# Adaptive-norm transformer block with attention, retention and gated convolution feed-forward

A Trainium2 kernel in Tile, and a series of changes to it. Each change is traced through the code, then its result is given.

The kernel computes the modulation vector from w_ada in paced generators, with the multiplies on the vector engine, while the tensor engine runs the projections from the normalised and transposed input. Most weights and activations are split into a float32r high part and a low part, and three products accumulate in PSUM. Working tiles come from pools whose tags have fixed slot counts: 46 for "u", 9 for "raw", 6 for "t" and 8 for the PSUM banks "ps". A Side object interleaves the attention, retention and feed-forward generators with the large matmul blocks. Data dependencies and slot releases, tracked by the framework, order the engines.

## The inputs

The reference program's inputs, by name, type and shape:

~~~text
x: float32 [1, 256, 2048]
c: float32 [1, 2048]
w_ada: float32 [1, 2048, 12288]
b_ada: float32 [1, 12288]
norm1_g: float32 [1, 2048]
w_in: float32 [1, 2048, 13312]
q_norm_g: float32 [1, 128]
k_norm_g: float32 [1, 128]
rel_bias: float32 [32, 8]
ret_norm_g: float32 [1, 2048]
w_attn_br: float32 [1, 1024, 2048]
w_ret_br: float32 [1, 2048, 2048]
w_o: float32 [1, 2048, 2048]
norm2_g: float32 [1, 2048]
w_up: float32 [1, 2048, 11264]
conv_w: float32 [1, 3, 11264]
conv_b: float32 [1, 11264]
w_down: float32 [1, 5632, 2048]
~~~

## The kernel

This version passes the check below.

~~~python
import math
from contextlib import ExitStack
import numpy as np
import concourse.bass as bass
import concourse.tile as tile
from concourse import mybir
from concourse.masks import make_identity
from concourse._compat import with_exitstack
F32 = mybir.dt.float32
F32R = mybir.dt.float32r
AF = mybir.ActivationFunctionType
ALU = mybir.AluOpType
AX = mybir.AxisListType
P = 128
D = 2048
S = 256
KC = D // P
HEADS = 8
FFN = 5632
FT = FFN // P
NADA = 6 * D // P
EPS = 1e-6
NG = 6
NB = 512
STEPS = ((0, 3), (3, 6), (6, 11))
K2 = STEPS[-1][1]
PLAIN = 2
ADA_FIRST = 0.75
ADA_RATE = 0.46
ADA_LAST = 0.38
SIDE_AHEAD = 150
FH = FT // 2
MASKED = -1e30
C_BADA = 0
C_G1 = C_BADA + NADA
C_G2 = C_G1 + KC
C_GR = C_G2 + KC
C_CW = C_GR + KC
C_CB = C_CW + 2 * FT * 3
C_GQ = C_CB + 2 * FT
C_GK = C_GQ + 1
N_SMALL = C_GK + 1
class Side:
    def __init__(self, tc, width):
        self.tc = tc
        self.width, self.active, self.queue = width, [], []
        self.paced, self.rate, self.due = None, 0.0, 0.0
    def add(self, gen):
        self.queue.append(gen)
    def pace(self, gen, rate):
        self.paced, self.rate, self.due = gen, rate, 0.0
    def until(self, done):
        while self.paced is not None and not done():
            if next(self.paced, self) is self:
                self.paced = None
    def pump(self, n=1.0):
        while len(self.active) < self.width and self.queue:
            self.active.append([self.queue.pop(0), 0])
        for e in list(self.active):
            e[1] -= n
            if e[1] <= 0:
                with self.tc.high_priority(offset=SIDE_AHEAD):
                    e[1] = next(e[0], None)
                if e[1] is None:
                    self.active.remove(e)
        self.due += self.rate * n
        while self.paced is not None and self.due >= 1:
            self.due -= 1
            next(self.paced, None)
    def drain(self):
        while self.active or self.queue:
            self.pump()
@with_exitstack
def block_kernel(ctx, tc, a, out):
    nc = tc.nc
    cpool = ctx.enter_context(tc.tile_pool(name="cpool", bufs=1))
    upool = ctx.enter_context(tc.tile_pool(name="upool", bufs=46))
    wpool = ctx.enter_context(tc.tile_pool(name="wpool", bufs=4))
    tpool = ctx.enter_context(tc.tile_pool(name="tpool", bufs=6))
    spool = ctx.enter_context(tc.tile_pool(name="spool", bufs=12))
    psum = ctx.enter_context(tc.tile_pool(name="psum", bufs=8, space=bass.MemoryType.PSUM))
    dpool = ctx.enter_context(tc.tile_pool(name="dpool", bufs=1, space=bass.MemoryType.DRAM))
    side = Side(tc, 2)
    def unit(name, dt=F32, shape=(P, 2, S)):
        return upool.tile(list(shape), dt, tag="u", name=name)
    def tmp(name, shape=(P, S), dt=F32):
        return tpool.tile(list(shape), dt, tag="t", name=name)
    def small(name, w):
        return spool.tile([P, w], F32, tag="s", name=name)
    def bank(name):
        return psum.tile([P, 512], F32, tag="ps", name=name)
    c4 = tmp("c4", (4, 512))
    nc.sync.dma_start(c4, a["c"].rearrange("o (p n) -> (o p) n", p=4))
    sm = cpool.tile([P, N_SMALL], F32, name="sm")
    nc.scalar.dma_start(sm[:, :C_CW], a["small"][:, :C_CW])
    x2 = cpool.tile([P, 2, D], F32, tag="x", name="x2")
    for t in range(2):
        for q in range(2):
            nc.sync.dma_start(x2[:, t, q * 1024:(q + 1) * 1024], a["x"][t, :, q * 1024:(q + 1) * 1024])
    ident = cpool.tile([P, P], F32, name="ident")
    make_identity(nc, ident)
    eps = cpool.tile([P, 1], F32, name="eps")
    nc.vector.memset(eps, EPS)
    parts = cpool.tile([P, NADA, 2], F32, name="parts")
    mod = cpool.tile([P, NADA], F32, name="mod")
    for j0 in (KC, 4 * KC):
        nc.gpsimd.tensor_scalar_add(sm[:, C_BADA + j0:C_BADA + j0 + KC], sm[:, C_BADA + j0:C_BADA + j0 + KC], 1.0)
    def split(hi, lo, src):
        nc.scalar.copy(hi, src)
        nc.vector.tensor_tensor(lo, src, hi.bitcast(F32), op=ALU.subtract)
    def row_selectors(name, rows, first, n):
        t = tmp(name, (rows, n, P), F32R)
        nc.scalar.copy(t, ident[:rows, first:first + n].unsqueeze(2).to_broadcast([rows, n, P]))
        return t
    warm = small("warm", 1)
    nc.scalar.activation(warm, eps, AF.Silu)
    crow = cpool.tile([P, D], F32, name="crow")
    sel4 = row_selectors("sel4", 4, 0, 4)
    c4h = tmp("c4h", (4, 512), F32R)
    c4l = tmp("c4l", (4, 512), F32R)
    split(c4h, c4l, c4)
    for q in range(4):
        ps = bank(f"c_{q}")
        nc.tensor.matmul(ps, sel4[:, q], c4h, start=True, stop=False)
        nc.tensor.matmul(ps, sel4[:, q], c4l, start=False, stop=True)
        nc.scalar.activation(crow[:, q * 512:(q + 1) * 512], ps, AF.Silu)
    def chunk(dram, c0, w):
        return dram[c0 * P:(c0 + w) * P].rearrange("(p c) -> p c", p=P)
    def load(src, w, name):
        raw = wpool.tile([P, 1024], F32, tag="raw", name=f"raw_{name}", bufs=9)
        nc.sync.dma_start(raw[:, :w], src)
        return raw
    def load_split(src, w, name):
        raw = load(src, w, name)
        hi = wpool.tile([P, 1024], F32R, tag="hi", name=f"hi_{name}")
        lo = wpool.tile([P, 1024], F32R, tag="lo", name=f"lo_{name}")
        split(hi[:, :w], lo[:, :w], raw[:, :w])
        return hi, lo
    def ada(jt):
        for h in range(2):
            t = wpool.tile([P, 1024], F32, tag="raw", name=f"ada_{jt}_{h}", bufs=9)
            nc.sync.dma_start(t, a["w_ada"][jt, h])
            tc.keep_in_program_order(nc.vector.scalar_tensor_tensor(
                t, t, 1.0, crow[:, h * 1024:(h + 1) * 1024], op0=ALU.mult, op1=ALU.mult,
                accum_out=parts[:, jt, h:h + 1]))
            yield
    def mods_of(eng, j0, n):
        m = mod[:, j0:j0 + n]
        eng.tensor_tensor(m, parts[:, j0:j0 + n, 0], parts[:, j0:j0 + n, 1], op=ALU.add)
        eng.tensor_tensor(m, m, sm[:, C_BADA + j0:C_BADA + j0 + n], op=ALU.add)
    def tok(act, part, t):
        return act[part][:, t * P:(t + 1) * P]
    def row_chunk(ps, hi, lo, acts, k0, n, m):
        def one(t, k, part, w, first, last):
            nc.tensor.matmul(ps[t], tok(acts[k0 + k], part, t), w[:, k * NB:(k + 1) * NB], start=first, stop=last)
        order = []
        if k0 + m == n:
            for t in range(2):
                order += [(t, k, part, hi) for k in range(m) for part in range(2)] + [(t, k, 0, lo) for k in range(m)]
        else:
            order += [(t, k, part, hi) for k in range(m) for t in range(2) for part in range(2)]
            order += [(t, k, 0, lo) for k in range(m) for t in range(2)]
        for i, (t, k, part, w) in enumerate(order):
            left = [o for o in order[i + 1:] if o[0] == t]
            one(t, k, part, w, k0 + k == 0 and part == 0 and w is hi, k0 + m == n and not left)
    def row_block(dram, acts, name):
        ps = [bank(f"{name}_{t}") for t in range(2)]
        n = len(acts)
        for k0 in range(0, n, 2):
            m = min(2, n - k0)
            hi, lo = load_split(chunk(dram, k0 * NB, m * NB), m * NB, f"{name}_{k0}")
            row_chunk(ps, hi, lo, acts, k0, n, m)
            side.pump(m / 2)
        return ps
    def rstd_of(dst, src, scale):
        nc.scalar.activation(dst, src, AF.Sqrt, bias=eps[:dst.shape[0]], scale=scale)
        nc.vector.reciprocal(dst, dst)
    ssq0 = small("ssq0", 8)
    for t in range(2):
        for q in range(4):
            sq = tmp(f"sq1_{t}_{q}", (P, NB))
            xq = x2[:, t, q * NB:(q + 1) * NB]
            at = ssq0[:, 4 * t + q:4 * t + q + 1]
            if t == 0:
                nc.scalar.activation(sq, xq, AF.Square, accum_out=at)
            else:
                nc.vector.scalar_tensor_tensor(sq, xq, 1.0, xq, op0=ALU.mult, op1=ALU.mult, accum_out=at)
    nc.scalar.activation(warm, crow[:, D - 1:], AF.Sqrt, bias=eps, scale=0.0)
    h1 = []
    turned = []
    plain = unit("h1_plain")
    mod6 = mod.rearrange("p (i k) -> p i k", k=KC)
    parts6 = parts.rearrange("p (i k) h -> p i k h", k=KC)
    bada6 = sm[:, C_BADA:C_BADA + NADA].rearrange("p (i k) -> p i k", k=KC)
    def norm_tile(k):
        m = mod6[:, 0:2, k]
        pin = tc.keep_in_program_order
        pin(nc.vector.tensor_tensor(m, parts6[:, 0:2, k, 0], parts6[:, 0:2, k, 1], op=ALU.add))
        pin(nc.vector.tensor_tensor(m, m, bada6[:, 0:2, k], op=ALU.add))
        scale = mod6[:, 1, k:k + 1]
        pin(nc.vector.tensor_tensor(scale, scale, sm[:, C_G1 + k:C_G1 + k + 1], op=ALU.mult))
        t = plain[:, k] if k < PLAIN else tmp(f"ht_{k}")
        nc.scalar.activation(t, turned[k // 2][:, k % 2 * S:(k % 2 + 1) * S], AF.Identity,
                             bias=mod6[:, 0, k:k + 1], scale=mod6[:, 1, k:k + 1])
        h = unit(f"h1_{k}", F32R)
        split(h[:, 0], h[:, 1], t)
        return h[:, 0], h[:, 1]
    def modulated():
        for k in range(KC):
            yield from ada(KC + k)
            yield from ada(k)
            h1.append(norm_tile(k))
            if k in (5, 9):
                turn_x(k // 4 + 1)
    side.pace(modulated(), ADA_FIRST)
    for _ in range(2):
        next(side.paced)
    rstd = small("rstd", 2)
    nc.vector.tensor_reduce(rstd, ssq0.rearrange("p (t n) -> p t n", n=4), axis=AX.X, op=ALU.add)
    rstd_of(rstd, rstd, 1.0 / D)
    def turn_x(q):
        xs = []
        for t in range(2):
            xs.append(tmp(f"xn1_{q}_{t}", (P, NB)))
            nc.scalar.activation(xs[t], x2[:, t, q * NB:(q + 1) * NB], AF.Copy, scale=rstd[:, t:t + 1])
        for i in range(2):
            pt = bank(f"xn_t{q}_{i}")
            for j in range(2):
                for t in range(2):
                    s = slice((2 * i + j) * P, (2 * i + j + 1) * P)
                    nc.tensor.transpose(pt[:, (2 * j + t) * P:(2 * j + t + 1) * P], xs[t][:, s], ident)
            turned.append(unit(f"xnT_{q}_{i}", shape=(P, NB)))
            nc.scalar.copy(turned[-1], pt)
    for q in range(2):
        turn_x(q)
    acc = [[None, None] for _ in range(2 * NG)]
    def g_chunk(banks, g, k, first, last):
        side.until(lambda: len(h1) > k)
        if k < PLAIN:
            raw = load(a["w_g"][k, g], 1024, f"g_{g}_{k}")
            for t in range(2):
                for j in range(2):
                    nc.tensor.matmul(banks[j][t], plain[:, k, t * P:(t + 1) * P], raw[:, j * NB:(j + 1) * NB],
                                     start=first, stop=last)
        else:
            hi, lo = load_split(a["w_g"][k, g], 1024, f"g_{g}_{k}")
            for part, w in ((0, hi), (1, hi), (0, lo)):
                for t in range(2):
                    for j in range(2):
                        nc.tensor.matmul(banks[j][t], tok(h1[k], part, t), w[:, j * NB:(j + 1) * NB],
                                         start=(first and part == 0 and w is hi), stop=(last and w is lo))
        side.pump()
    def g_out(step, g, banks):
        for j in range(2):
            for t in range(2):
                n = 2 * g + j
                if step == 0:
                    acc[n][t] = unit(f"acc_{n}_{t}", shape=(P, NB))
                    nc.scalar.copy(acc[n][t], banks[j][t])
                elif j == 0:
                    e = tmp(f"ev{step}_{n}_{t}", (P, NB))
                    nc.scalar.copy(e, banks[j][t])
                    nc.gpsimd.tensor_tensor(acc[n][t], acc[n][t], e, op=ALU.add)
                else:
                    nc.vector.tensor_tensor(acc[n][t], banks[j][t], acc[n][t], op=ALU.add)
    for step, (ka, kb) in enumerate(STEPS):
        for gs in ((0, 1), (2,), (3,), (4,), (5,)) if step == 0 else tuple((g,) for g in range(NG)):
            banks = {g: [[bank(f"g{step}_{g}_{j}_{t}") for t in range(2)] for j in range(2)] for g in gs}
            for k in range(ka, kb):
                for g in gs:
                    g_chunk(banks[g], g, k, k == ka, k == kb - 1)
                    if k == kb - 1:
                        g_out(step, g, banks[g])
    side.until(lambda: len(h1) == KC)
    mods = [2 * KC]
    def rest_of_mod():
        for jt in range(2 * KC, 6 * KC):
            yield from ada(jt)
            if jt % KC == KC - 1:
                j0 = jt + 1 - KC
                mods_of(nc.gpsimd, j0, KC)
                if j0 == 4 * KC:
                    m = mod[:, j0:j0 + KC]
                    nc.gpsimd.tensor_tensor(m, m, sm[:, C_G2:C_G2 + KC], op=ALU.mult)
            mods[0] = jt + 1
    def finish_block(n):
        ps = row_block(a["w_pair"][n], h1[K2:], f"fp_{n}")
        for t in range(2):
            nc.vector.tensor_tensor(acc[n][t], ps[t], acc[n][t], op=ALU.add)
        return acc[n]
    cosT = cpool.tile([P, 2, P // 2], F32, name="cosT")
    sinT = cpool.tile([P, 2, P], F32, name="sinT")
    for dst, src in ((sm[:, C_CW:], a["small"][:, C_CW:]), (cosT.rearrange("p t d -> p (t d)"), a["cos"]),
                     (sinT.rearrange("p t d -> p (t d)"), a["sin"])):
        nc.gpsimd.tensor_copy(dst[:, :1], acc[0][0][:, :1])
        nc.sync.dma_start(dst, src)
    def heads_of(n, name, scale=None):
        us = []
        for i in range(2):
            pt = bank(f"{name}_t{n}_{i}")
            for j in range(2):
                for t in range(2):
                    s = slice((2 * i + j) * P, (2 * i + j + 1) * P)
                    nc.tensor.transpose(pt[:, (2 * j + t) * P:(2 * j + t + 1) * P], acc[n][t][:, s], ident)
            u = unit(f"{name}_{n}_{i}", shape=(P, NB))
            if scale is None:
                nc.scalar.copy(u, pt)
            else:
                nc.scalar.activation(u, pt, AF.Copy, scale=scale)
            us.append(u)
        return us
    heads = 2 * HEADS
    ssq1 = cpool.tile([P, 2, heads], F32, name="ssq1")
    gg = cpool.tile([P, 1], F32, name="gg")
    qT, kT = [None] * 4, [None] * 4
    def query_heads(n):
        for t in range(2):
            sq = tmp(f"qksq_{n}_{t}", (P, NB))
            nc.scalar.activation(sq, acc[n][t], AF.Square)
            nc.vector.tensor_reduce(ssq1[:, t, 4 * n:4 * n + 4], sq.rearrange("p (h d) -> p h d", d=P), axis=AX.X,
                                    op=ALU.add)
        yield 1
        if n < 2:
            qT[2 * n:2 * n + 2] = heads_of(n, "q")
            yield 1
    def key_scales():
        rstd_of(ssq1.rearrange("p t h -> p (t h)"), ssq1.rearrange("p t h -> p (t h)"), 1.0 / P)
        nc.vector.scalar_tensor_tensor(gg, sm[:, C_GQ:C_GQ + 1], P ** -0.5, sm[:, C_GK:C_GK + 1],
                                       op0=ALU.mult, op1=ALU.mult)
        for n in range(2, 4):
            for t in range(2):
                k = acc[n][t].rearrange("p (h d) -> p h d", d=P)
                nc.gpsimd.tensor_tensor(k, k, ssq1[:, t, 4 * n:4 * n + 4].unsqueeze(2).to_broadcast([P, 4, P]),
                                        op=ALU.mult)
        yield 3
        for n in range(2, 4):
            kT[2 * n - 4:2 * n - 2] = heads_of(n, "k", gg)
            yield 1
    for n in range(4):
        finish_block(n)
        side.add(query_heads(n))
    side.drain()
    rel = cpool.tile([32, HEADS], F32, name="rel")
    nc.sync.dma_start(rel, a["rel_bias"])
    onehot = tmp("onehot", (32, 383))
    nc.sync.dma_start(onehot, a["onehot"])
    maskrow = tmp("maskrow", (HEADS, 383))
    nc.sync.dma_start(maskrow, a["maskrow"])
    bdram = dpool.tile([HEADS, 383], F32, name="bdram")
    def bias_rows():
        psr = bank("psr")
        nc.tensor.matmul(psr[:HEADS, :383], rel, onehot, start=True, stop=True)
        brow = tmp("brow", (HEADS, 383))
        nc.vector.tensor_tensor(brow, psr[:HEADS, :383], maskrow, op=ALU.add)
        nc.sync.dma_start(bdram, brow)
        yield 1
    def bias_of(h):
        t = tmp(f"brev_{h}", (P, S))
        row = bdram[h:h + 1, :]
        nc.sync.dma_start(t, bass.AP(tensor=row.tensor, offset=row.offset, ap=[[1, P], [1, S]]))
        u = cpool.tile([P, 384], F32, tag="bd", name=f"bias_{h}", bufs=3)
        nc.gpsimd.tensor_copy(u[:, P:], t[:, ::-1])
        nc.gpsimd.tensor_copy(u[:, :P], t[:, P - 1::-1])
        return u
    def value_block(dram, name):
        ps = row_block(dram, h1, name)
        us = [unit(f"{name}_u{i}") for i in range(2)]
        for t in range(2):
            for i in range(2):
                nc.scalar.copy(us[i][:, t, :], ps[t][:, i * S:(i + 1) * S])
        return us
    side.add(bias_rows())
    side.add(key_scales())
    side.pace(rest_of_mod(), ADA_RATE)
    va = []
    for b in range(2):
        va += value_block(a["w_va"][b], f"va{b}")
    side.drain()
    yaT = [None] * HEADS
    biases = {}
    def attention(h):
        bias = biases.pop(h)
        if h + 2 < HEADS:
            biases[h + 2] = bias_of(h + 2)
        ps = bank(f"sc_{h}")
        q, k = (u[h // 2][:, (h % 2) * S:(h % 2 + 1) * S] for u in (qT, kT))
        nc.tensor.matmul(ps[:, 0:P], q[:, 0:P], k[:, 0:P], start=True, stop=True)
        nc.tensor.matmul(ps[:, P:384], q[:, P:S], k, start=True, stop=True)
        lg = tmp(f"lg_{h}", (P, 384))
        mx = small(f"mx_{h}", 2)
        sums = small(f"sums_{h}", 2)
        spans = (slice(0, P), slice(P, 384))
        for t, s in enumerate(spans):
            nc.vector.scalar_tensor_tensor(lg[:, s], ps[:, s], ssq1[:, t, h:h + 1], bias[:, s],
                                           op0=ALU.mult, op1=ALU.add)
            nc.vector.tensor_reduce(mx[:, t:t + 1], lg[:, s], axis=AX.X, op=ALU.max, negate=True)
            nc.scalar.activation(lg[:, s], lg[:, s], AF.Exp, bias=mx[:, t:t + 1], accum_out=sums[:, t:t + 1])
        rs = small(f"rsum_{h}", 2)
        nc.vector.reciprocal(rs, sums)
        for t, s in enumerate(spans):
            nc.gpsimd.tensor_scalar_mul(lg[:, s], lg[:, s], rs[:, t:t + 1])
        yield 6
        pt = bank(f"pt_{h}")
        for i in range(3):
            nc.tensor.transpose(pt[:, i * P:(i + 1) * P], lg[:, i * P:(i + 1) * P], ident)
        pts = tmp(f"pts_{h}", (P, 384))
        nc.scalar.copy(pts, pt[:, :384])
        yield 2
        v = va[h // 2]
        hs = slice((h % 2) * P, (h % 2 + 1) * P)
        po = bank(f"po_{h}")
        nc.tensor.matmul(po[:, :S], v[:, 0, hs], pts[:, 0:S], start=True, stop=False)
        nc.tensor.matmul(po[:, P:S], v[:, 1, hs], pts[:, S:384], start=False, stop=True)
        y = unit(f"yaT_{h}", F32R)
        split(y[:, 0], y[:, 1], po[:, :S])
        yaT[h] = (y[:, 0], y[:, 1])
        yield 1
    for h in range(2):
        biases[h] = bias_of(h)
    for h in range(HEADS):
        side.add(attention(h))
    qrT, krT = [None] * 4, [None] * 4
    def rotated(n):
        for t in range(2):
            x = acc[n][t]
            xs = x.rearrange("p (h s d) -> p h s d", s=2, d=P // 2)
            x8 = x.rearrange("p (a d) -> p a d", d=P // 2)
            sw = tmp(f"sw_{n}_{t}", (P, 4, 2, P // 2))
            sn = sinT[:, t].rearrange("p (s d) -> p s d", s=2)
            for s in range(2):
                nc.gpsimd.tensor_tensor(sw[:, :, s], xs[:, :, 1 - s], sn[:, s].unsqueeze(1).to_broadcast([P, 4, P // 2]),
                                        op=ALU.mult)
            nc.gpsimd.tensor_tensor(x8, x8, cosT[:, t].unsqueeze(1).to_broadcast([P, 8, P // 2]), op=ALU.mult)
            nc.gpsimd.tensor_tensor(x8, x8, sw.rearrange("p h s d -> p (h s) d"), op=ALU.add)
        yield 6
        dst = qrT if n < 6 else krT
        dst[2 * (n % 2):2 * (n % 2) + 2] = heads_of(n, "r")
        yield 1
    side.width = 3
    for n in range(4, 8):
        finish_block(n)
        side.queue.insert(0, rotated(n))
    for n in range(8, 12):
        for u in finish_block(n):
            nc.scalar.activation(u, u, AF.Silu)
    yrT = [None] * KC
    decays = {}
    def decay_of(h):
        t = cpool.tile([P, 384], F32, tag="bd", name=f"dec_{h}", bufs=3)
        nc.sync.dma_start(t, a["decay"][h])
        return t
    def retention(h, v):
        if h == 0:
            decays[0] = decay_of(0)
        dec = decays.pop(h)
        if h + 1 < HEADS:
            decays[h + 1] = decay_of(h + 1)
        q, k = (u[h // 2][:, (h % 2) * S:(h % 2 + 1) * S] for u in (qrT, krT))
        sg = [u[:, (h % 2) * S:(h % 2 + 1) * S] for u in acc[8 + h // 2]]
        ps = bank(f"rs_{h}")
        nc.tensor.matmul(ps[:, 0:S], k[:, 0:P], q, start=True, stop=True)
        nc.tensor.matmul(ps[:, S:384], k[:, P:S], q[:, P:S], start=True, stop=True)
        st = tmp(f"st_{h}", (P, 384))
        nc.vector.tensor_tensor(st, ps[:, :384], dec, op=ALU.mult)
        yield 1
        py = bank(f"py_{h}")
        nc.tensor.matmul(py[:, 0:S], st[:, 0:P], v[:, 0], start=True, stop=True)
        nc.tensor.matmul(py[:, S:512], st[:, P:S], v[:, 0], start=True, stop=False)
        nc.tensor.matmul(py[:, S:512], st[:, S:384], v[:, 1], start=False, stop=True)
        mv = small(f"mv_{h}", 4)
        yn = tmp(f"yn_{h}", (P, 2, S))
        for t in range(2):
            bs = small(f"bs_{h}_{t}", 6)
            nc.vector.bn_stats(bs, py[:, t * S:(t + 1) * S])
            nc.vector.bn_aggr(mv[:, 2 * t:2 * t + 2], bs)
            nc.vector.scalar_tensor_tensor(yn[:, t], py[:, t * S:(t + 1) * S], mv[:, 2 * t:2 * t + 1], sg[t],
                                           op0=ALU.subtract, op1=ALU.mult)
        rs = small(f"rrs_{h}", 2)
        nc.scalar.activation(rs, mv.rearrange("p (t s) -> p t s", s=2)[:, :, 1], AF.Sqrt, bias=eps)
        nc.vector.reciprocal(rs, rs)
        for t in range(2):
            nc.scalar.activation(yn[:, t], yn[:, t], AF.Copy, scale=rs[:, t:t + 1])
        yield 3
        pt = bank(f"rpt_{h}")
        for e in range(2):
            for t in range(2):
                nc.tensor.transpose(pt[:, (2 * e + t) * P:(2 * e + t + 1) * P], yn[:, t, e * P:(e + 1) * P], ident)
        for e in range(2):
            p = pt[:, e * S:(e + 1) * S]
            g = sm[:, C_GR + 2 * h + e:C_GR + 2 * h + e + 1]
            y = unit(f"yrT_{h}_{e}", F32R)
            nc.scalar.activation(y[:, 0], p, AF.Copy, scale=g)
            nc.vector.scalar_tensor_tensor(y[:, 1], p, g, y[:, 0].bitcast(F32), op0=ALU.mult, op1=ALU.subtract)
            yrT[2 * h + e] = (y[:, 0], y[:, 1])
        yield 1
    side.width = 2
    for b in range(4):
        vr = value_block(a["w_vr"][b], f"vr{b}")
        for i in range(2):
            side.add(retention(2 * b + i, vr[i]))
    merged = []
    for n in range(4):
        ya = row_block(a["w_attn_br"][n], yaT, f"ya_{n}")
        ga = row_block(a["w_col"][n], h1, f"ga_{n}")
        ms = []
        for t in range(2):
            sg = tmp(f"sga_{n}_{t}", (P, NB))
            nc.scalar.activation(sg, ga[t], AF.Sigmoid)
            m = unit(f"m_{n}_{t}", shape=(P, NB))
            nc.vector.tensor_tensor(m, ya[t], sg, op=ALU.mult)
            ms.append(m)
        merged.append(ms)
    side.drain()
    def pair_bank(name, us, i):
        pt = bank(name)
        for j in range(2):
            for t in range(2):
                s = slice((2 * i + j) * P, (2 * i + j + 1) * P)
                nc.tensor.transpose(pt[:, (2 * j + t) * P:(2 * j + t + 1) * P], us[t][:, s], ident)
        return pt
    def pair_acts(name, src):
        hi, lo = (unit(f"{name}_{w}", F32R, (P, NB)) for w in "hl")
        split(hi, lo, src)
        return [(hi[:, j * S:(j + 1) * S], lo[:, j * S:(j + 1) * S]) for j in range(2)]
    mT = [None] * KC
    def turn_merged(n):
        yield 1
        for i in range(2):
            mT[4 * n + 2 * i:4 * n + 2 * i + 2] = pair_acts(f"mT_{n}_{i}", pair_bank(f"mt_{n}_{i}", merged[n], i))
        yield 1
    for n in range(4):
        yr = row_block(a["w_ret_br"][n], yrT, f"yr_{n}")
        gb = row_block(a["w_col"][4 + n], h1, f"gb_{n}")
        for t in range(2):
            sg = tmp(f"sgb_{n}_{t}", (P, NB))
            nc.scalar.activation(sg, gb[t], AF.Sigmoid)
            nc.vector.tensor_tensor(sg, yr[t], sg, op=ALU.mult)
            nc.vector.tensor_tensor(merged[n][t], sg, merged[n][t], op=ALU.add)
        side.add(turn_merged(n))
    side.drain()
    gdram = [dpool.tile([KC, P], F32, name=f"gdram_{i}") for i in range(2)]
    def gate_rows(i, j0):
        pt = bank(f"grow_{i}")
        nc.tensor.transpose(pt[:KC, :P], mod[:, j0:j0 + KC], ident)
        r = tmp(f"grow_{i}", (KC, P))
        nc.scalar.copy(r, pt[:KC, :P])
        nc.sync.dma_start(gdram[i], r)
        us = []
        for b in range(4):
            u = unit(f"gate{i}_{b}", shape=(P, NB))
            src = gdram[i][4 * b:4 * b + 1, :]
            nc.sync.dma_start(u, bass.AP(tensor=src.tensor, offset=src.offset, ap=[[0, P], [1, NB]]))
            us.append(u)
        return us
    side.until(lambda: mods[0] >= 3 * KC)
    gate1 = gate_rows(0, 2 * KC)
    ssq2 = small("ssq2", 8)
    nc.scalar.activation(warm, sg[:, :1], AF.Sqrt, bias=eps, scale=0.0)
    for n in range(4):
        o = row_block(a["w_o"][n], mT, f"o_{n}")
        for t in range(2):
            xn = x2[:, t, n * NB:(n + 1) * NB]
            y = tmp(f"og_{n}_{t}", (P, NB))
            nc.vector.tensor_tensor(y, o[t], gate1[n], op=ALU.mult)
            nc.vector.tensor_tensor(xn, xn, y, op=ALU.add)
            nc.scalar.activation(y, xn, AF.Square, accum_out=ssq2[:, 4 * t + n:4 * t + n + 1])
    side.until(lambda: mods[0] >= 5 * KC)
    rstd2 = small("rstd2", 2)
    nc.vector.tensor_reduce(rstd2, ssq2.rearrange("p (t n) -> p t n", n=4), axis=AX.X, op=ALU.add)
    rstd_of(rstd2, rstd2, 1.0 / D)
    h2 = []
    for n in range(4):
        xs = []
        for t in range(2):
            y = tmp(f"xn_{n}_{t}", (P, NB))
            nc.vector.tensor_scalar_mul(y, x2[:, t, n * NB:(n + 1) * NB], rstd2[:, t:t + 1])
            xs.append(y)
        for i in range(2):
            pt = pair_bank(f"xt_{n}_{i}", xs, i)
            y = tmp(f"ht2_{n}_{i}", (P, NB))
            for j in range(2):
                k = 4 * n + 2 * i + j
                nc.scalar.activation(y[:, j * S:(j + 1) * S], pt[:, j * S:(j + 1) * S], AF.Identity,
                                     bias=mod[:, 3 * KC + k:3 * KC + k + 1], scale=mod[:, 4 * KC + k:4 * KC + k + 1])
            h2 += pair_acts(f"h2_{n}_{i}", y)
    side.rate = ADA_LAST
    def hidden(b, us, gT):
        cvs = []
        for i in range(2):
            pt = pair_bank(f"ut_{b}_{i}", us, i)
            cv = tmp(f"cv_{b}_{i}", (P, 2, S))
            for j in range(2):
                n = i * FT + 2 * b + j
                p = pt[:, j * S:(j + 1) * S]
                w = [sm[:, C_CW + 3 * n + q:C_CW + 3 * n + q + 1] for q in range(3)]
                nc.scalar.activation(cv[:, j], p, AF.Identity, bias=sm[:, C_CB + n:C_CB + n + 1], scale=w[2])
                nc.vector.scalar_tensor_tensor(cv[:, j, 1:], p[:, :S - 1], w[1], cv[:, j, 1:], op0=ALU.mult, op1=ALU.add)
                nc.vector.scalar_tensor_tensor(cv[:, j, 2:], p[:, :S - 2], w[0], cv[:, j, 2:], op0=ALU.mult, op1=ALU.add)
            cvs.append(cv)
        yield 1
        nc.scalar.activation(cvs[1], cvs[1], AF.Silu)
        nc.gpsimd.tensor_tensor(cvs[0], cvs[0], cvs[1], op=ALU.mult)
        yield 1
        gT += pair_acts(f"gT_{b}", cvs[0].rearrange("p a t -> p (a t)"))
        yield 1
    side.width = 3
    gate2 = None
    for half in range(2):
        gT = []
        for b in range(half * FH // 2, half * FH // 2 + FH // 2):
            ps = row_block(a["w_up"][b], h2, f"up_{b}")
            us = []
            for t in range(2):
                u = tmp(f"u_{b}_{t}", (P, NB))
                nc.scalar.copy(u, ps[t])
                us.append(u)
            side.add(hidden(b, us, gT))
        side.drain()
        if half == 0:
            side.until(lambda: mods[0] == 6 * KC)
            gate2 = gate_rows(1, 5 * KC)
        for n in range(4):
            o = row_block(a["w_down"][half, n], gT, f"dn_{half}_{n}")
            for t in range(2):
                xn = x2[:, t, n * NB:(n + 1) * NB]
                y = tmp(f"dg_{half}_{n}_{t}", (P, NB))
                nc.vector.tensor_tensor(y, o[t], gate2[n], op=ALU.mult)
                if half == 0:
                    nc.gpsimd.tensor_tensor(xn, xn, y, op=ALU.add)
                else:
                    nc.vector.tensor_tensor(y, xn, y, op=ALU.add)
                    nc.scalar.dma_start(out[t * P:(t + 1) * P, n * NB:(n + 1) * NB], y)
def _tables():
    f32 = np.float32
    half = P // 2
    freqs = np.power(f32(10000.0), -np.arange(half, dtype=f32) / f32(half)).astype(f32)
    ang = np.arange(S, dtype=f32)[:, None] * freqs[None, :]
    cos, sin = np.cos(ang).astype(f32), np.sin(ang).astype(f32)
    gamma = np.log1p(-np.power(2.0, -5.0 - np.arange(HEADS)))
    diff = np.arange(S)[None, :] - np.arange(P)[:, None]
    dec = np.where(diff >= 0, np.exp(gamma[:, None, None] * np.maximum(diff, 0)), 0.0) * P ** -0.5
    dec = np.concatenate([dec, dec[:, :, :P]], axis=2)
    dist = np.arange(383) - 127
    n = np.maximum(dist, 0)
    nf = np.maximum(n, 1).astype(f32)
    large = 16 + (np.log(nf / f32(16)) / f32(math.log(8.0)) * f32(16)).astype(np.int32)
    bucket = np.where(n < 16, n, np.minimum(large, 31))
    onehot = (np.arange(32)[:, None] == bucket[None, :]) & (dist >= 0)[None, :]
    mask = np.broadcast_to(np.where(dist >= 0, 0.0, MASKED), (HEADS, 383))
    return {
        "cos": _halves(cos),
        "sin": _halves(np.concatenate([-sin, sin], axis=1)),
        "decay": np.ascontiguousarray(dec.astype(f32)),
        "onehot": np.ascontiguousarray(onehot.astype(f32)),
        "maskrow": np.ascontiguousarray(mask.astype(f32)),
    }
def _halves(v):
    return np.ascontiguousarray(v.reshape(2, P, -1).transpose(1, 0, 2).reshape(P, -1).astype(np.float32))
def _chunks(w):
    n, k, c = w.shape
    w = w.reshape(n, k // P, P, c).transpose(0, 2, 1, 3).reshape(n, P, -1)
    cuts = range(0, w.shape[2], 1024)
    return np.ascontiguousarray(np.concatenate([w[:, :, i:i + 1024].reshape(n, -1) for i in cuts], axis=1))
def _tiles(w, width):
    k, n = w.shape
    return w.reshape(k, n // width, width).transpose(1, 0, 2)
def _cols(v):
    return np.asarray(v).reshape(-1, P).T
def kernel(x, c, w_ada, b_ada, norm1_g, w_in, q_norm_g, k_norm_g, rel_bias, ret_norm_g, w_attn_br, w_ret_br,
           w_o, norm2_g, w_up, conv_w, conv_b, w_down):
    import concourse.bacc as bacc
    from concourse.bass_utils import run_bass_kernel_spmd
    (x, c, w_ada, b_ada, norm1_g, w_in, q_norm_g, k_norm_g, rel_bias, ret_norm_g, w_attn_br, w_ret_br, w_o,
     norm2_g, w_up, conv_w, conv_b, w_down) = (np.asarray(v) for v in (
         x, c, w_ada, b_ada, norm1_g, w_in, q_norm_g, k_norm_g, rel_bias, ret_norm_g, w_attn_br, w_ret_br, w_o,
         norm2_g, w_up, conv_w, conv_b, w_down))
    wi = w_in[0]
    wg = np.concatenate([wi[:, 0:2048], wi[:, 3072:5120], wi[:, 7168:9216]], axis=1)
    arrays = {
        "x": np.ascontiguousarray(x[0].reshape(2, P, D)),
        "c": np.ascontiguousarray(c),
        "small": np.ascontiguousarray(np.concatenate([
            _cols(b_ada[0]), _cols(norm1_g[0]), _cols(norm2_g[0]), _cols(ret_norm_g[0]),
            conv_w[0].reshape(3, 2 * FT, P).transpose(2, 1, 0).reshape(P, -1), _cols(conv_b[0]),
            _cols(q_norm_g[0]), _cols(k_norm_g[0])], axis=1)),
        "w_ada": np.ascontiguousarray(
            w_ada[0].T.reshape(NADA, P, 2, 1024).transpose(0, 2, 1, 3)),
        "w_g": np.ascontiguousarray(wg[:K2 * P].reshape(K2, P, NG, 1024).transpose(0, 2, 1, 3)),
        "w_pair": _chunks(_tiles(wg[K2 * P:], NB)),
        "w_va": _chunks(_tiles(wi[:, 2048:3072], NB)),
        "w_vr": _chunks(_tiles(wi[:, 5120:7168], NB)),
        "w_col": _chunks(_tiles(wi[:, 9216:], NB)),
        "rel_bias": np.ascontiguousarray(rel_bias),
        "w_attn_br": _chunks(_tiles(w_attn_br[0], NB)),
        "w_ret_br": _chunks(_tiles(w_ret_br[0], NB)),
        "w_o": _chunks(_tiles(w_o[0], NB)),
        "w_up": _chunks(w_up[0].reshape(D, 2, FT // 2, 2 * P).transpose(2, 0, 1, 3).reshape(FT // 2, D, NB)),
        "w_down": np.stack([_chunks(_tiles(w_down[0][i * FH * P:(i + 1) * FH * P], NB)) for i in range(2)]),
        **_tables(),
    }
    nc = bacc.Bacc("TRN2", target_bir_lowering=False, num_devices=1)
    aps = {n: nc.dram_tensor(f"in_{n}", v.shape, mybir.dt.from_np(v.dtype), kind="ExternalInput").ap()
           for n, v in arrays.items()}
    out = nc.dram_tensor("out", (S, D), F32, kind="ExternalOutput").ap()
    with tile.TileContext(nc, schedule_with_timeline_sim=True) as tc:
        block_kernel(tc, aps, out)
    r = run_bass_kernel_spmd(nc, [{f"in_{n}": v for n, v in arrays.items()}], core_ids=[0])
    return np.ascontiguousarray(r.results[0]["out"])[None]
~~~

## The check

Each version is built for the chip and then run in the instruction-level simulator with its race detector on. The run must end, and the outputs must be finite and agree with the reference within bounds. A version can fail by a data race (a PSUM bank conflict among them), a semaphore race, a deadlock, NaN or inf, wrong values, a read of memory that it has not written, or a refusal by the build. The simulator fills memory that was never written with NaN and refuses most reads of bytes that still belong to an earlier tile. Tile gives a tile its slot at its first write; tiles of one tag take their slots in the order in which the code first writes them, while other ready work may be reordered; a deadlock over slots is found when the kernel is built.

## Change 1, to the kernel above

~~~diff
--- before.py
+++ after.py
@@ -210,7 +210,7 @@
             yield from ada(KC + k)
             yield from ada(k)
             h1.append(norm_tile(k))
-            if k in (5, 9):
+            if k % 4 == 1 and k < 13:
                 turn_x(k // 4 + 1)
     side.pace(modulated(), ADA_FIRST)
     for _ in range(2):
@@ -231,8 +231,7 @@
                     nc.tensor.transpose(pt[:, (2 * j + t) * P:(2 * j + t + 1) * P], xs[t][:, s], ident)
             turned.append(unit(f"xnT_{q}_{i}", shape=(P, NB)))
             nc.scalar.copy(turned[-1], pt)
-    for q in range(2):
-        turn_x(q)
+    turn_x(0)
     acc = [[None, None] for _ in range(2 * NG)]
     def g_chunk(banks, g, k, first, last):
         side.until(lambda: len(h1) > k)
~~~

The change calls only turn_x(0) before the projection and lets modulated call turn_x(1), turn_x(2) and turn_x(3) after k = 1, 5 and 9. Two things are to be checked: whether turned[k // 2] exists and holds block k when norm_tile(k) reads it, and whether the xn_t1 banks can get "ps" slots independently of the matmuls that finish groups 0 and 1.

`turn_x(0)` appends indices 0 and 1, which serve `norm_tile(0)` to `norm_tile(3)`. The calls after k = 1, 5 and 9 append indices 2 and 3, 4 and 5, 6 and 7, before `norm_tile(4)`, `norm_tile(8)` and `norm_tile(12)` read them. Every block finds its own tile.

The first group tuple of step 0 is `(0, 1)`, with four banks per group. `g_chunk` for k = 0 writes all eight before the chunk of group 0, k = 1 forces `norm_tile(1)` through `side.until`. `turn_x(1)` follows in the same resumption, so xn_t1_0 asks for a "ps" slot when all 8 are held.

Those banks are read out by `g_out` only at `k == kb - 1`, which is k = 2. The k = 2 matmuls need both parts of h1_2. That tile has tag "u", and the code first writes it after xnT_1_0 and xnT_1_1, so it cannot take its slot ahead of them. xnT_1_0 is filled by `nc.scalar.copy(turned[-1], pt)` from xn_t1_0. So xn_t1_0 waits for `g_out`, `g_out` for h1_2, h1_2 for xnT_1_0, and xnT_1_0 for xn_t1_0.

Verdict: it deadlocks.

Result: the version deadlocked.

~~~text
DeadlockException: Deadlock detected!
Tile xn_t1_0_223 (needed by I-224, InstMatmult from kernel.py::231) is waiting for a slot of tag 'ps' of pool 'psum' (bufs=8); all of that tag's slots are held by g0_0_0_0_167, g0_0_0_1_168, g0_0_1_0_169, g0_0_1_1_170, g0_1_0_0_171, g0_1_0_1_172, g0_1_1_0_173, g0_1_1_1_174.
Tile ada_4_1_450 (needed by I-451, InstDMACopy from kernel.py::142) is waiting for a slot of tag 'raw' of pool 'wpool' (bufs=9); all of that tag's slots are held by ada_19_0_269, ada_20_0_393, ada_20_1_402, raw_g_2_0_331, raw_g_2_1_340, raw_g_3_0_379, raw_g_3_1_396, raw_g_4_0_438, raw_g_4_1_444.
If the tiles on a line above must be live at the same time, raise bufs= for their tag or give some of them another tag.
  line 704, in kernel: with tile.TileContext(nc, schedule_with_timeline_sim=True) as tc:
~~~

## Change 2, to the kernel above

~~~diff
--- before.py
+++ after.py
@@ -257,14 +257,12 @@
                 if step == 0:
                     acc[n][t] = unit(f"acc_{n}_{t}", shape=(P, NB))
                     nc.scalar.copy(acc[n][t], banks[j][t])
-                elif j == 0:
-                    e = tmp(f"ev{step}_{n}_{t}", (P, NB))
-                    nc.scalar.copy(e, banks[j][t])
-                    nc.gpsimd.tensor_tensor(acc[n][t], acc[n][t], e, op=ALU.add)
                 else:
                     nc.vector.tensor_tensor(acc[n][t], banks[j][t], acc[n][t], op=ALU.add)
     for step, (ka, kb) in enumerate(STEPS):
         for gs in ((0, 1), (2,), (3,), (4,), (5,)) if step == 0 else tuple((g,) for g in range(NG)):
+            if step == 0 and gs[0] in (2, 3):
+                turn_x(gs[0])
             banks = {g: [[bank(f"g{step}_{g}_{j}_{t}") for t in range(2)] for j in range(2)] for g in gs}
             for k in range(ka, kb):
                 for g in gs:
@@ -330,7 +328,7 @@
         for n in range(2, 4):
             for t in range(2):
                 k = acc[n][t].rearrange("p (h d) -> p h d", d=P)
-                nc.gpsimd.tensor_tensor(k, k, ssq1[:, t, 4 * n:4 * n + 4].unsqueeze(2).to_broadcast([P, 4, P]),
+                nc.vector.tensor_tensor(k, k, ssq1[:, t, 4 * n:4 * n + 4].unsqueeze(2).to_broadcast([P, 4, P]),
                                         op=ALU.mult)
         yield 3
         for n in range(2, 4):
~~~

The change adds all later partial sums in g_out on the vector engine, moves the key scaling there, and calls turn_x(2) and turn_x(3) within step 0. Two things are to be checked: whether the 46 "u" slots suffice for the xnT, acc and h1 tiles in first-write order, and whether turned[k // 2] is block k's tile, given the turn_x calls in modulated.

Through step 0 the "u" first writes are four xnT tiles, h1_plain, h1_0 to h1_4, 24 acc tiles and the four new xnT tiles: 38. Then come h1_5, two xnT_2 repeats from `modulated`, h1_6 to h1_9, two xnT_3 repeats and h1_10 to h1_15, 53 in all. Seven reuse a slot, beginning with the second xnT_3 repeat. Earlier in the code, the first four xnT tiles have their last reads in `norm_tile(0)` to `norm_tile(7)`, h1_plain has its last in step 0, and the two xnT_2 repeats are never read. That frees seven slots, none through a later tile.

`turn_x(2)` and `turn_x(3)` append indices 4 to 7 before groups 2 and 3. `norm_tile(5)` comes in resumption 25 of `modulated`, during step 1, so the repeats land at 8 to 11, beyond the largest `k // 2`, 7.

The xn_t2 and xn_t3 banks follow the g0 banks of groups 0 to 2, whose matmuls read h1_plain and h1_2 and no later h1 tile. The repeated calls stand where the kernel above already has them. Each moved partial-sum add has one PSUM input, as the PSUM page of the Trainium skill requires.

Verdict: it passes the check.

Result: the version passed the check.

## Change 3, to the kernel above

~~~diff
--- before.py
+++ after.py
@@ -210,29 +210,21 @@
             yield from ada(KC + k)
             yield from ada(k)
             h1.append(norm_tile(k))
-            if k in (5, 9):
-                turn_x(k // 4 + 1)
     side.pace(modulated(), ADA_FIRST)
     for _ in range(2):
         next(side.paced)
     rstd = small("rstd", 2)
     nc.vector.tensor_reduce(rstd, ssq0.rearrange("p (t n) -> p t n", n=4), axis=AX.X, op=ALU.add)
     rstd_of(rstd, rstd, 1.0 / D)
-    def turn_x(q):
-        xs = []
-        for t in range(2):
-            xs.append(tmp(f"xn1_{q}_{t}", (P, NB)))
-            nc.scalar.activation(xs[t], x2[:, t, q * NB:(q + 1) * NB], AF.Copy, scale=rstd[:, t:t + 1])
-        for i in range(2):
-            pt = bank(f"xn_t{q}_{i}")
+    for i in range(KC // 2):
+        pt = bank(f"xn_t{i}")
+        for t in range(2):
+            xn = tmp(f"xn1_{i}_{t}")
+            nc.scalar.activation(xn, x2[:, t, i * S:(i + 1) * S], AF.Copy, scale=rstd[:, t:t + 1])
             for j in range(2):
-                for t in range(2):
-                    s = slice((2 * i + j) * P, (2 * i + j + 1) * P)
-                    nc.tensor.transpose(pt[:, (2 * j + t) * P:(2 * j + t + 1) * P], xs[t][:, s], ident)
-            turned.append(unit(f"xnT_{q}_{i}", shape=(P, NB)))
-            nc.scalar.copy(turned[-1], pt)
-    for q in range(2):
-        turn_x(q)
+                nc.tensor.transpose(pt[:, (2 * j + t) * P:(2 * j + t + 1) * P], xn[:, j * P:(j + 1) * P], ident)
+        turned.append(unit(f"xnT_{i}", shape=(P, NB)))
+        nc.scalar.copy(turned[i], pt)
     acc = [[None, None] for _ in range(2 * NG)]
     def g_chunk(banks, g, k, first, last):
         side.until(lambda: len(h1) > k)
~~~

The change removes turn_x and transposes all of x before the projection, in eight 256-column pieces with smaller xn1 tiles. Two things are to be checked: whether each turned[i] has the channel and token layout that norm_tile slices, and whether the eight xnT tiles, held until their norm_tile reads, fit with the acc and h1 tiles in the 46 "u" slots.

Piece i scales columns `i * S:(i + 1) * S` of both token halves, which are channel blocks 2i and 2i + 1. The transpose for block j, half t writes columns `(2 * j + t) * P` onward, so columns `j * S` to `(j + 1) * S` hold the 256 tokens of block 2i + j in order. `turned[k // 2][:, k % 2 * S:(k % 2 + 1) * S]` is then block k. The four transposes fill disjoint quarters of a bank and accumulate nothing, which the PSUM page of the Trainium skill allows.

The "u" tiles are eight xnT, h1_plain, 24 acc and 16 h1: 49 for 46 slots. All acc tiles are first written in step 0, so the three that reuse a slot are h1_13, h1_14 and h1_15. Earlier in the code, h1_plain is last read in step 0, and xnT_0 to xnT_5 in `norm_tile(0)` to `norm_tile(11)`. Seven slots are free for three requests.

Each xn_t bank is emptied by `nc.scalar.copy(turned[i], pt)`, and all eight copies precede the first g0 bank in the code, so none waits on a projection matmul.

Verdict: it passes the check.

Result: the version passed the check.

## Change 4, on top of change 3

~~~diff
--- before.py
+++ after.py
@@ -223,8 +223,11 @@
             nc.scalar.activation(xn, x2[:, t, i * S:(i + 1) * S], AF.Copy, scale=rstd[:, t:t + 1])
             for j in range(2):
                 nc.tensor.transpose(pt[:, (2 * j + t) * P:(2 * j + t + 1) * P], xn[:, j * P:(j + 1) * P], ident)
-        turned.append(unit(f"xnT_{i}", shape=(P, NB)))
-        nc.scalar.copy(turned[i], pt)
+        if i > 0:
+            u = unit(f"xnT_{i}", shape=(P, NB))
+            nc.scalar.copy(u, pt)
+            pt = u
+        turned.append(pt)
     acc = [[None, None] for _ in range(2 * NG)]
     def g_chunk(banks, g, k, first, last):
         side.until(lambda: len(h1) > k)
~~~

The change keeps the first transposed piece in its PSUM bank xn_t0 as turned[0], and copies only the other seven to xnT tiles. Two things are to be checked: whether norm_tile(0) and norm_tile(1) read from xn_t0 the values that the copy would have held, and whether xn_t0 is released without depending on a matmul that waits for its "ps" slot.

xn_t0 is an fp32 bank of 512 columns, the width of an xnT tile, and `nc.scalar.copy(u, pt)` would pass its values on unchanged. `norm_tile(0)` and `norm_tile(1)` read it with `nc.scalar.activation`, and the PSUM page of the Trainium skill lets ScalarE read PSUM in any dtype. The slices `0:S` and `S:2 * S` give the same blocks.

The last reader of xn_t0 is the activation in `norm_tile(1)`, in resumption nine of `modulated`. In code order the eight g0 banks of groups 0 and 1 are first written sooner, so xn_t0 and seven of them fill the 8 "ps" slots, and g0_1_1_1 waits for that activation.

The activation needs the w_ada multiplies for blocks 17 and 1, and writes h1_plain, which already has its slot. ada_1_1 is the tenth "raw" tile. It can follow ada_16_0, whose multiply needs only its own load and `crow`; of the "raw" tiles, the waiting matmul holds only raw_g_1_0. The vector and scalar work printed ahead of the activation reads no g0 bank. So it runs, xn_t0 is freed, and g0_1_1_1 takes the slot.

Verdict: it passes the check.

Result: the version passed the check.
